# A change to a kernel

A Trainium2 kernel in raw Bass. Each change is traced through the code before it is run; then its result is given, and at the end why.

## The inputs

From the reference program:

~~~python
D_MODEL = 2048
BATCH = 1
SEQ = 256
DEPTH = 2
EPS = 1e-5
ROPE_THETA = 500000.0
BLOCK = 128
NEG_INF = -1e30
SWA_WINDOW = 128
A_Q_HEADS = 16
A_KV_HEADS = 4
A_HEAD_DIM = 64
A_Q_COLS = A_Q_HEADS * A_HEAD_DIM
A_KV_COLS = A_KV_HEADS * A_HEAD_DIM
B_WIDTH = 1024
CONV_WIDTH = 3
IN0_SPLITS = [A_Q_COLS, A_Q_COLS + A_KV_COLS, A_Q_COLS + 2 * A_KV_COLS,
              A_Q_COLS + 2 * A_KV_COLS + B_WIDTH, A_Q_COLS + 2 * A_KV_COLS + 2 * B_WIDTH]
IN0_COLS = A_Q_COLS + 2 * A_KV_COLS + 3 * B_WIDTH
MIX0_WIDTH = A_Q_COLS + B_WIDTH
C_Q_RANK = 512
C_HEADS = 16
C_HEAD_DIM = 128
IDX_HEADS = 16
IDX_HEAD_DIM = 64
INDEX_TOPK = 256
IN1_SPLITS = [C_Q_RANK, C_Q_RANK + C_HEAD_DIM, C_Q_RANK + 2 * C_HEAD_DIM,
              C_Q_RANK + 2 * C_HEAD_DIM + IDX_HEAD_DIM]
IN1_COLS = C_Q_RANK + 2 * C_HEAD_DIM + IDX_HEAD_DIM + IDX_HEADS
UQ_COLS = C_HEADS * C_HEAD_DIM + IDX_HEADS * IDX_HEAD_DIM
MIX1_WIDTH = C_HEADS * C_HEAD_DIM
PEER_HEADS = 8
PEER_N_KEYS = 128
def setup_inputs(seed: int = 0) -> dict:
    key = jax.random.key(seed)
    ks = jax.random.split(key, 24)
    f32 = jnp.float32
    def nrm(k, shape, scale):
        return jax.random.normal(k, shape, f32) * scale
    def gain(k, n):
        return 1.0 + 0.02 * jax.random.normal(k, (n,), f32)
    return {
        'x': jax.random.normal(ks[0], (BATCH, SEQ, D_MODEL), f32),
        'positions': jnp.broadcast_to(jnp.arange(SEQ, dtype=jnp.int32), (BATCH, SEQ)),
        'norm_mix0': gain(ks[1], D_MODEL),
        'w_in0': nrm(ks[2], (D_MODEL, IN0_COLS), D_MODEL ** -0.5),
        'sinks0': nrm(ks[3], (A_Q_HEADS,), 0.5),
        'conv_w0': nrm(ks[4], (CONV_WIDTH, B_WIDTH), CONV_WIDTH ** -0.5),
        'w_out0': nrm(ks[5], (MIX0_WIDTH, D_MODEL), MIX0_WIDTH ** -0.5),
        'norm_ffn0': gain(ks[6], D_MODEL),
        'peer_wq0': nrm(ks[7], (D_MODEL, PEER_HEADS * PEER_QDIM), D_MODEL ** -0.5),
        'peer_keys0': nrm(ks[8], (PEER_HEADS, 2, PEER_N_KEYS, PEER_HALF), PEER_HALF ** -0.5),
        'peer_u0': nrm(ks[9], (PEER_EXPERTS, D_MODEL), D_MODEL ** -0.5),
        'peer_v0': nrm(ks[10], (PEER_EXPERTS, D_MODEL), 0.25),
        'norm_mix1': gain(ks[11], D_MODEL),
        'w_in1': nrm(ks[12], (D_MODEL, IN1_COLS), D_MODEL ** -0.5),
        'g_qa1': gain(ks[13], C_Q_RANK),
        'w_uq1': nrm(ks[14], (C_Q_RANK, UQ_COLS), C_Q_RANK ** -0.5),
        'w_out1': nrm(ks[15], (MIX1_WIDTH, D_MODEL), MIX1_WIDTH ** -0.5),
        'norm_ffn1': gain(ks[16], D_MODEL),
        'peer_wq1': nrm(ks[17], (D_MODEL, PEER_HEADS * PEER_QDIM), D_MODEL ** -0.5),
        'peer_keys1': nrm(ks[18], (PEER_HEADS, 2, PEER_N_KEYS, PEER_HALF), PEER_HALF ** -0.5),
        'peer_u1': nrm(ks[19], (PEER_EXPERTS, D_MODEL), D_MODEL ** -0.5),
        'peer_v1': nrm(ks[20], (PEER_EXPERTS, D_MODEL), 0.25),
        'norm_final': gain(ks[21], D_MODEL),
    }
def setup_inputs(seed=0):
    import zlib
    import numpy as np
    out = dict(_drawn_inputs(seed))
    spreads = {}
    factors = {'sinks0': 3.546, 'g_qa1': 2.877, 'norm_ffn1': 3.737, 'norm_final': 2.76}
    for name, (base, spread) in spreads.items():
        noise = np.random.default_rng([zlib.crc32(name.encode()), seed]).standard_normal(out[name].shape)
        drawn = base * np.exp(spread * noise) if base else spread * noise
        out[name] = __import__('jax').numpy.asarray(drawn.astype(out[name].dtype))
    for name, factor in factors.items():
        out[name] = (out[name] * factor).astype(out[name].dtype)
    return out
~~~

## The kernel

This version passes the check below. Parts that the changes do not touch are left out, as marked.

~~~python
from contextlib import ExitStack
import numpy as np
import concourse.bass as bass
from concourse import mybir
P = 128
D = 2048
T = 256
NB = T // P
KT_ = D // P
CH = 512
EPS = 1e-5
NEG = -1e30
TAKEN = -3e38
ROPE_THETA = 500000.0
HALF_ROT = 16
CONV_COLS = 1024
Q_RANK = 512
IN1_COLS = 848
TOPK_KEYS = 64
HEADS = 16
PEER_H = 8
PEER_K = 16
NKEY = 128
SLOTS = PEER_H * PEER_K
RING = 8
WSLOTS = 4
TRANSPOSES = [("h0", 0, 8), ("qk0", 0, 6), ("keys0", 0, 4), ("h1", 0, 4), ("h1", 1, 4)] + [
    (name, b, n) for b in (0, 1) for name, n in (("h2", 4), ("cq", 1), ("qk1", 7), ("keys1", 4), ("h3", 4))]
LARGE = [("in0_qkv", 0, 6, 3), ("in0_conv", 0, 12, 0), ("out0", 0, 8, 4)]
SMALL = [("wq0", 0, 16, 4), ("out0", 1, 16, 4), ("wq0", 1, 16, 4)] + [
    (name, b, tiles, chunks) for b in (0, 1)
    for name, tiles, chunks in (("in1", 8, 2), ("uq", 6, 6), ("out1", 16, 4), ("wq1", 16, 4))]
CONV_ORDER = (2, 3, 4, 5, 0, 1)
HALVES = 2 * len(CONV_ORDER)
CONV_BESIDE = [(2, 3), (4, 5), (6,), (7,), (8,), (9,), (10,), (11,)]
NORMS = [(0, (0, 1)), (1, (0,)), (1, (1,)), (2, (0,)), (3, (0,)), (2, (1,)), (3, (1,)),
         (4, (0,)), (4, (1,))]
HEAD_OF_PLACE = [(0, 2, 1, 3), (0, 1, 2, 3)]
def ahead(table, name, b):
    return table[:[row[:2] for row in table].index((name, b))]
def tr_before(name, b=0):
    return sum(row[2] for row in ahead(TRANSPOSES, name, b))
def tiles_before(name, b=0):
    return sum(row[2] for row in ahead(LARGE if (name, b) in [r[:2] for r in LARGE] else SMALL, name, b))
def chunk_before(name, b=0):
    return sum(row[3] for row in ahead(LARGE + SMALL, name, b))
def copied_before(name, b=0):
    return sum(row[3] for row in ahead(LARGE + SMALL, name, b) if not row[0].startswith("out"))
def added_before(name, b=0):
    return 2 + sum(row[3] for row in ahead(LARGE + SMALL, name, b) if row[0].startswith("out"))
def gains_loaded(n):
    return 1 + sum(NORMS[i][0] != NORMS[i - 1][0] for i in range(1, n + 1))
def norm_before(n):
    return sum(len(blocks) for _, blocks in NORMS[:n])
def program(nc, x, positions, norm_mix0, w_in0, sinks0, conv_w0, w_out0, norm_ffn0, peer_wq0,
            peer_keys0, peer_u0, peer_v0, norm_mix1, w_in1, g_qa1, w_uq1, w_out1, norm_ffn1,
            peer_wq1, peer_keys1, peer_u1, peer_v1, norm_final, out):
    fp32 = mybir.dt.float32
    bf16 = mybir.dt.bfloat16
    u32 = mybir.dt.uint32
    i32 = mybir.dt.int32
    ALU = mybir.AluOpType
    ACT = mybir.ActivationFunctionType
    AX = mybir.AxisListType
    ctx = ExitStack()
    with ctx:
        def sb(name, shape, dt=fp32):
            return ctx.enter_context(nc.sbuf_tensor(name, shape, dt))
        def sem(name):
            return ctx.enter_context(nc.semaphore(name))
        X = sb("X", [P, NB, D])
        H = sb("H", [P, NB, D])
        HT = sb("HT", [P, KT_, T])
        MT = sb("MT", [P, KT_, T])
        PR = sb("PR", [P, 9216])
        A = sb("A", [P, 4096])
        ring = sb("ring", [P, RING, D])
# ... lines 78 to 80 left out
        KT = sb("KT", [P, 1024])
        ident = sb("ident", [P, P])
        band = sb("band", [P, T])
        keep = sb("keep", [P, T])
        VB = sb("VB", [P, NB, P])
# ... lines 86 to 102 left out
        gate = sb("gate", [P, NB, SLOTS])
# ... lines 104 to 106 left out
        wgt = sb("wgt", [P, SLOTS])
        ps = ctx.enter_context(nc.psum_tensor("ps", [P, 8 * 512], fp32))
        def flat(t):
            return t[:, :, :].rearrange("p a b -> p (a b)")
        Hf, MTf = flat(H), flat(MT)
        QKV = PR[:, 0:3072].rearrange("p (b n) -> p b n", b=NB)
        GATES = PR[:, 3072:9216].rearrange("p (g t) -> p g t", t=T)
        PKT0 = PR[:, 4096:6144].rearrange("p (g n) -> p g n", n=NKEY)
        PKN0 = Hf[:, 2048:4096].rearrange("p (g n) -> p g n", n=NKEY)
        C1, UQ = PR[:, 0:IN1_COLS], PR[:, IN1_COLS:IN1_COLS + 3072]
        PQT = PR[:, 0:2048].rearrange("p (g t) -> p g t", t=P)
        PKT1 = PR[:, 2048:4096].rearrange("p (g n) -> p g n", n=NKEY)
        IQT = PR[:, 8192:9216].rearrange("p (g t) -> p g t", t=P)
# ... lines 120 to 123 left out
        MTB = MTf.rearrange("p (b k t) -> p b k t", b=NB, t=P)
# ... lines 125 to 128 left out
        SC = [[A[:, 0:1024], A[:, 1024:2048]], [A[:, 0:1024]] * 2]
        PT = [[A[:, 2048:3072], A[:, 3072:4096]], [A[:, 1024:2048]] * 2]
        SC, PT = ([[t.rearrange("p (h k) -> p h k", h=4) for t in pair] for pair in both] for both in (SC, PT))
        IXL = A[:, 0:1024].rearrange("p (h k) -> p h k", h=4)
        ixsum = A[:, 1024:1024 + T]
        junk = kdup[:, :].bitcast(bf16)
        def inA(at, groups, n):
            return A[:, at:at + groups * n].rearrange("p (g n) -> p g n", n=n)
        top_s, top_i = inA(0, 2 * PEER_H, PEER_K), inA(256, 2 * PEER_H, PEER_K).bitcast(u32)
        best_s, best_j = inA(512, PEER_H, PEER_K), inA(640, PEER_H, PEER_K).bitcast(u32)
        gelu = A[:, 1280:1280 + SLOTS]
        half_j, half_i = inA(768, 2, SLOTS).bitcast(u32), inA(1024, 2, SLOTS)
        wring = ring[:, :, :].rearrange("p (s two) n -> p s (two n)", two=2)
        def wtile(slot):
            return wring[:, slot, :].rearrange("p (k n) -> p k n", n=CH)
        def small(t):
            return t.rearrange("p (k n) -> p k n", n=CH)
        tiles_l0 = [small(t) for t in (PR[:, 2048:4096], PR[:, 6144:8192], A[:, 2048:4096], HTf[:, 2048:4096])]
        tiles_l1 = [small(t) for t in (PR[:, 4096:6144], PR[:, 6144:8192], A[:, 2048:4096], MTf[:, 2048:4096])]
        def bank(i, n=1, w=512):
            return ps[:, i * 512:(i + n - 1) * 512 + w]
        last_h, last_x = bank(0, 4), bank(4, 4)
        x_loaded, gain_loaded, small_loaded = sem("x_loaded"), sem("gain_loaded"), sem("small_loaded")
        keys_loaded, out_stored = sem("keys_loaded"), sem("out_stored")
        w_loaded = [sem(f"w_loaded{i}") for i in range(WSLOTS)]
        w_used = sem("w_used")
        s_loaded = [sem(f"s_loaded{i}") for i in range(WSLOTS)]
        s_used = sem("s_used")
        keys1_loaded = sem("keys1_loaded")
# ... lines 158 to 174 left out
        part_read = sem("part_read")
        heads_routed = sem("heads_routed")
        landed = [sem(f"landed{i}") for i in range(RING)]
        ring_free = sem("ring_free")
        dots_saved, dots_ready, gelu_ready = sem("dots_saved"), sem("dots_ready"), sem("gelu_ready")
        lifted = sem("lifted")
        vec_step, act_step, pool_step = sem("vec_step"), sem("act_step"), sem("pool_step")
        gains = [norm_mix0, norm_ffn0, norm_mix1, norm_ffn1, norm_final]
        keys_dram = [peer_keys0, peer_keys1]
        u_dram, v_dram = [peer_u0, peer_u1], [peer_v0, peer_v1]
        def transposes(stage, b=0):
            def pack(srcs, dst):
                return [(srcs[i:i + 4], dst(i)) for i in range(0, len(srcs), 4)]
            def cols(t, n, at=0):
                return [t[:, at + k * P:at + (k + 1) * P] for k in range(n)]
            if stage == "h0":
# ... lines 191 to 214 left out
            def load_qkv_tile(n):
                sp.dma_start(wtile(n % WSLOTS), w_in0.rearrange("(h k p) n -> h p k n", h=2, p=P)
                             [n % 2][:, :, (n // 2) * CH:(n // 2 + 1) * CH]).then_inc(w_loaded[n % WSLOTS], 16)
# ... lines 218 to 228 left out
            def load_chunks(n0, w, c0, chunks):
                w = w.rearrange("(h k p) n -> h p k n", h=2, p=P)
                with sp.Fori(0, chunks // 2) as i:
                    for c in range(2):
                        for h in range(2):
                            n = n0 + 2 * c + h
                            sp.wait_ge(w_used, i * 4 + (n - WSLOTS + 1))
                            sp.dma_start(wtile(n % WSLOTS), w[h][:, :, bass.ds((i * 2 + (c0 + c)) * CH, CH)]
                                         ).then_inc(w_loaded[n % WSLOTS], 16)
            def load_gain(n):
                sp.wait_ge(h_ready, norm_before(n))
                sp.dma_start(gain[:, :], gains[NORMS[n][0]].partition_broadcast(P)).then_inc(gain_loaded, 16)
# ... lines 241 to 249 left out
            def load_quarters(name, b, w, tiles):
                w = w.rearrange("(q k p) n -> q p k n", q=4, p=P)
                n0 = tiles_before(name, b)
                with sp.Fori(0, 4) as i:
                    for q in range(4):
                        slot = (n0 + q) % WSLOTS
                        sp.wait_ge(s_used, i * 4 + (n0 + q + 1))
                        sp.dma_start(tiles[slot], w[q][:, :, bass.ds(i * CH, CH)]).then_inc(s_loaded[slot], 16)
# ... lines 258 to 290 left out
        def _(pool):
            steps = [0]
            def link(ins):
                steps[0] += 1
                ins.then_inc(pool_step, 1)
                pool.wait_ge(pool_step, steps[0])
            nc.gpsimd.iota(iota16[:, :], pattern=[[1, PEER_K]], base=0, channel_multiplier=0,
                           allow_small_or_imprecise_dtypes=True)
            nc.gpsimd.memset(ident[:, :], 0.0)
            link(nc.gpsimd.memset(band[:, :], 0.0))
            nc.gpsimd.affine_select(out=ident[:, :], in_=ident[:, :], compare_op=ALU.not_equal, fill=1.0,
                                    base=0, pattern=[[-1, P]], channel_multiplier=1)
            nc.gpsimd.affine_select(out=band[:, 0:P], in_=band[:, 0:P], compare_op=ALU.is_gt, fill=NEG,
                                    base=0, pattern=[[1, P]], channel_multiplier=-1)
            nc.gpsimd.affine_select(out=band[:, P:T], in_=band[:, P:T], compare_op=ALU.is_ge, fill=NEG,
                                    base=0, pattern=[[-1, P]], channel_multiplier=1).then_inc(consts_ready, 1)
            bg, cg, hx = (GATES[:, 8 * i:8 * i + 8, :] for i in range(3))
            tmp = Hf[:, 0:2048].rearrange("p (g t) -> p g t", t=T)
            def tap(w):
                return conv_w[:, w, :].unsqueeze(2).broadcast_to([P, 8, T])
            pool.wait_ge(small_loaded, 64)
            pool.wait_ge(half_copied, 8)
            link(nc.gpsimd.tensor_tensor(cg, cg, hx, ALU.mult))
            nc.gpsimd.tensor_tensor(hx, cg, tap(2), ALU.mult)
            link(nc.gpsimd.tensor_tensor(tmp, cg, tap(1), ALU.mult))
            link(nc.gpsimd.tensor_tensor(hx[:, :, 1:T], hx[:, :, 1:T], tmp[:, :, 0:T - 1], ALU.add))
            link(nc.gpsimd.tensor_tensor(tmp, cg, tap(0), ALU.mult))
            link(nc.gpsimd.tensor_tensor(hx[:, :, 2:T], hx[:, :, 2:T], tmp[:, :, 0:T - 2], ALU.add))
            pool.wait_ge(half_copied, HALVES)
            hx, bg = (t.rearrange("p g (b t) -> p g b t", b=NB) for t in (hx, bg))
            nc.gpsimd.tensor_tensor(MTB[:, :, 8:16, :].rearrange("p b g t -> p g b t"), hx, bg,
                                    ALU.mult).then_inc(conv_done, 1)
            pool.wait_ge(pv_done, 8)
            pool.wait_ge(conv_done, 1)
            pool.dma_start(PKN0, peer_keys0.rearrange("h c n d -> n (h c) d")).then_inc(keys_loaded, 16)
            def gather(layer, b, table, phase):
                for n in range(SLOTS):
                    if phase == 0 and n % PEER_K == 0:
                        pool.wait_ge(heads_routed, n // PEER_K + 1)
                    pool.wait_ge(ring_free, phase * SLOTS + n + 1)
                    pool.indirect_dma_start(ring[:, n % RING, :], None, table,
                                            bass.IndirectOffsetOnAxis(eidx[:, b, n:n + 1], 0)
                                            ).then_inc(landed[n % RING], 16)
            pool.wait_ge(w_used, sum(row[2] for row in LARGE))
            for layer in range(2):
                for b in range(NB):
                    if layer or b:
                        pool.wait_ge(routed, layer * NB + b + 1)
                    gather(layer, b, u_dram[layer], layer * 4 + b * 2)
                    gather(layer, b, v_dram[layer], layer * 4 + b * 2 + 1)
        @block.scalar
        def _(act):
            steps = [0]
            def link(ins):
                steps[0] += 1
                ins.then_inc(act_step, 1)
                act.wait_ge(act_step, steps[0])
            def squares(n):
                for b in NORMS[n][1]:
                    nc.scalar.activation(H[:, b, :], X[:, b, :], ACT.Square,
                                         accum_out=stat[:, 0, b:b + 1]).then_inc(sq_done, 1)
                act.wait_ge(var_ready, n + 1)
                bs = slice(NORMS[n][1][0], NORMS[n][1][-1] + 1)
                nc.scalar.activation(stat[:, 3, bs], stat[:, 2, bs], ACT.Sqrt).then_inc(root_ready, 1)
            def copy_transposes(stage, b=0):
                n0 = tr_before(stage, b)
                for n, (srcs, dst) in enumerate(transposes(stage, b)):
                    act.wait_ge(tr_done, n0 + n + 1)
                    nc.scalar.copy(dst, bank(n, w=len(srcs) * P).rearrange("p (g n) -> p g n", n=P)).then_inc(tr_copied, 1)
            def copy_queries(name, b):
                m0 = chunk_before(name, b)
                with act.Fori(0, 2) as i:
                    for c in range(2):
                        act.wait_ge(chunk_done, i * 2 + (m0 + c + 1))
                        src = bank(4 * ((m0 + c) % 2), 4).rearrange("p (g n) -> p g n", n=512)[:, :, 0:P]
                        nc.scalar.copy(PQT[:, bass.ds(i * 8 + c * 4, 4), :], src).then_inc(chunk_copied, 1)
            def exps(layer, q):
                act.wait_ge(sc_read, q + 1)
                pr, nk = q % 2, (q % 8) // 4 + 1
                s = SC[layer][pr]
                for h in range(4):
                    last = nc.scalar.activation(s[:, h, 0:nk * P], s[:, h, 0:nk * P], ACT.Exp,
                                                bias=soft[:, pr, 0, h:h + 1], accum_out=soft[:, pr, 1, h:h + 1])
                if layer == 0:
                    last = nc.scalar.activation(soft[:, pr, 3, :], soft[:, pr, 2, :], ACT.Exp)
                last.then_inc(exp_done, 1)
            def copy_out(layer, q):
                pr, b, g, nk = q % 2, (q % 8) // 4, q % 4, (q % 8) // 4 + 1
                act.wait_ge(pt_done, q + 1)
                if layer == 1 or q >= 2:
                    act.wait_ge(pv_done, q - 1 + layer)
                src = bank(2, 2).rearrange("p (h n) -> p h n", h=4)[:, :, 0:nk * P]
                nc.scalar.copy(PT[layer][pr][:, :, 0:nk * P], src).then_inc(pt_copied, 1)
                act.wait_ge(pv_done, q + 1)
                n = (2, 4)[layer]
                dst = MT1[:, 4 * g:4 * g + 4, :] if layer else MTB[:, b, 2 * g:2 * g + 2, :]
                nc.scalar.copy(dst, bank(4 + pr, w=n * P).rearrange("p (h n) -> p h n", h=n)).then_inc(pv_copied, 1)
            def gate_exp(layer, b):
                act.wait_ge(best_ready, layer * NB + b + 1)
                nc.scalar.activation(gate[:, b, :], gate[:, b, :], ACT.Exp).then_inc(gexp_done, 1)
            def gelus(layer, b):
                act.wait_ge(dots_ready, layer * NB + b + 1)
                nc.scalar.activation(gelu[:, :], dots[:, :], ACT.Gelu).then_inc(gelu_ready, 1)
            act.wait_ge(x_loaded, 32)
            squares(0)
            copy_transposes("h0")
            act.wait_ge(angles_ready, 1)
            nc.scalar.activation(sinT[:, :, :], ang[:, :, :], ACT.Sin)
            nc.scalar.activation(cosT[:, :, :], ang[:, :, :], ACT.Sin, scale=0.5).then_inc(sines_ready, 1)
            for c in range(3):
                act.wait_ge(chunk_done, c + 1)
                for b in range(NB):
                    last = nc.scalar.copy(QKV[:, b, c * CH:(c + 1) * CH], bank(4 * (c % 2) + b))
                last.then_inc(chunk_copied, 1)
            def copy_half(n):
                act.wait_ge(half_done, n + 1)
                g = 4 * CONV_ORDER[n // 2] + 2 * (n % 2)
                nc.scalar.copy(GATES[:, g:g + 2, :], bank(6 + n % 2).rearrange("p (g t) -> p g t", t=T)
                               ).then_inc(half_copied, 1)
# ... lines 410 to 419 left out
            for b in range(NB):
                act.wait_ge(chunk_added, added_before("out0", b) + 4)
                squares(1 + b)
                if b == 0:
                    copy_transposes("keys0")
                copy_transposes("h1", b)
                copy_queries("wq0", b)
                if b:
                    gelus(0, 0)
                gate_exp(0, b)
            def copy_token_chunk(m, dst, width=CH):
                act.wait_ge(chunk_done, m + 1)
                nc.scalar.copy(dst, bank(4 * (m % 2), w=width)).then_inc(chunk_copied, 1)
            for b in range(NB):
                act.wait_ge(ring_free, RING + 2 * SLOTS * (b + 1))
                squares(3 + 2 * b)
                copy_transposes("h2", b)
                m0 = chunk_before("in1", b)
                copy_token_chunk(m0, C1[:, 0:CH])
                act.wait_ge(chunk_done, m0 + 2)
                nc.scalar.copy(VB[:, b, :], bank(4 * ((m0 + 1) % 2))[:, P:2 * P])
                copy_token_chunk(m0 + 1, C1[:, CH:IN1_COLS], IN1_COLS - CH)
                act.wait_ge(chunk_copied, copied_before("uq", b))
                nc.scalar.activation(A[:, 0:CH], C1[:, 0:CH], ACT.Square,
                                     accum_out=stat[:, 0, b:b + 1]).then_inc(cq_sq, 1)
                act.wait_ge(cq_var, b + 1)
                nc.scalar.activation(stat[:, 3, b:b + 1], stat[:, 2, b:b + 1], ACT.Sqrt).then_inc(cq_root, 1)
                copy_transposes("cq", b)
# ... lines 448 to 454 left out
                gelus(b, 1 - b)
                copy_transposes("keys1", b)
                act.wait_ge(chunk_added, added_before("out1", b) + 4)
                squares(4 + 2 * b)
                copy_transposes("h3", b)
                copy_queries("wq1", b)
                gate_exp(1, b)
            act.wait_ge(routed, 4)
            for c in range(4):
                nc.scalar.copy(bank(c), H[:, 1, c * CH:(c + 1) * CH]).then_inc(lifted, 1)
            for c in range(4):
                nc.scalar.copy(bank(4 + c), X[:, 1, c * CH:(c + 1) * CH]).then_inc(lifted, 1)
            act.wait_ge(ring_free, RING + 6 * SLOTS)
            squares(7)
            gelus(1, 1)
            act.wait_ge(ring_free, RING + 8 * SLOTS)
            nc.scalar.activation(H[:, 1, :], last_x, ACT.Square, accum_out=stat[:, 0, 1:2]).then_inc(sq_done, 1)
            act.wait_ge(var_ready, 9)
            nc.scalar.activation(stat[:, 3, 1:2], stat[:, 2, 1:2], ACT.Sqrt).then_inc(root_ready, 1)
        @block.tensor
        def _(pe):
            def transpose_stage(stage, b=0):
                n0 = tr_before(stage, b)
                banks = transposes(stage, b)
                for n, (srcs, dst) in enumerate(banks):
                    for i, s in enumerate(srcs):
                        last = nc.tensor.transpose(ps[:, n * 512 + i * P:n * 512 + (i + 1) * P], s, ident[:, :])
                    last.then_inc(tr_done, 1)
                pe.wait_ge(tr_copied, n0 + len(banks))
            def chunk_ends(used, count):
                pe.wait_ge(used, count)
                pe.nop(nofuse=True).then_inc(chunk_done, 1)
            def chunk_tile(m, tile, lhs, k0, count, width=CH, tokens=None):
                for k in range(tile.shape[1]):
                    kk = k0 + k
# ... lines 490 to 499 left out
            def conv_half(n):
                n0 = tiles_before("in0_conv") + n // 2 * 2
                if n >= 2:
                    pe.wait_ge(half_copied, n - 1)
                for g in (0, 1):
                    at = (6 + n % 2) * 512 + g * T
                    for t in range(2):
                        slot = (n0 + t) % WSLOTS
                        pe.wait_ge(w_loaded[slot], 16 * ((n0 + t) // WSLOTS + 1))
                        for k in range(8):
                            c = (n % 2 * 2 + g) * P
                            last = nc.tensor.matmul(ps[:, at:at + T], wtile(slot)[:, k, c:c + P], HT[:, 8 * t + k, :],
                                                    start=(t == k == 0), stop=(t == 1 and k == 7))
                        if n % 2 and g:
                            last.then_inc(w_used, 1)
                if n % 2:
                    pe.wait_ge(w_used, n0 + 2)
                    pe.nop(nofuse=True).then_inc(half_done, 1)
                else:
                    last.then_inc(half_done, 1)
            def out0_loop():
                n0, m0, done = tiles_before("out0"), chunk_before("out0"), added_before("out0")
                with pe.Fori(0, 2) as i:
                    for c in range(2):
                        pe.wait_ge(chunk_added, i * 2 + (done + c - 1))
                        for t in range(2):
                            n = n0 + 2 * c + t
                            if t:
                                pe.wait_ge(conv_done, 1)
                            pe.wait_ge(w_loaded[n % WSLOTS], i * 16 + 16 * (n // WSLOTS + 1))
                            chunk_tile(m0 + c, wtile(n % WSLOTS), MTB[:, 0, :, :], 8 * t, KT_).then_inc(w_used, 1)
                        chunk_ends(w_used, i * 4 + (n0 + 2 * c + 2))
            def small_loop(name, b, tiles, lhs, tokens, drained, d0):
                n0, m0 = tiles_before(name, b), chunk_before(name, b)
                with pe.Fori(0, 2) as i:
                    for c in range(2):
                        pe.wait_ge(drained, i * 2 + (d0 + c - 1))
                        for t in range(4):
                            n = n0 + 4 * c + t
                            pe.wait_ge(s_loaded[n % WSLOTS], i * 32 + 16 * (n // WSLOTS + 1))
                            chunk_tile(m0 + c, tiles[n % WSLOTS], lhs, 4 * t, KT_, tokens=tokens).then_inc(s_used, 1)
                        chunk_ends(s_used, i * 8 + (WSLOTS + n0 + 4 * c + 4))
# ... lines 542 to 556 left out
            def values(layer, q):
                pr, b, g, nk = q % 2, (q % 8) // 4, q % 4, (q % 8) // 4 + 1
                pe.wait_ge(prob_ready, q + 1)
                if q >= 1:
                    pe.wait_ge(pt_copied, q)
                for i in range(4):
                    for kb in range(nk):
                        last = nc.tensor.transpose(ps[:, 1024 + i * T + kb * P:1024 + i * T + (kb + 1) * P],
                                                   SC[layer][pr][:, i, kb * P:(kb + 1) * P], ident[:, :])
                last.then_inc(pt_done, 1)
                pe.wait_ge(pt_copied, q + 1)
                if q >= 2:
                    pe.wait_ge(pv_copied, q - 1)
                for i in range(4):
                    h = 4 * g + HEAD_OF_PLACE[layer][i]
                    for kb in range(nk):
                        if layer == 0:
                            r = 64 * (h % 2)
                            c = (4 + pr) * 512 + (h % 4 // 2) * P
                            o = ps[r:r + 64, c:c + P]
                            lhs = QKV[:, kb, 1280 + g * 64:1280 + (g + 1) * 64]
                        else:
                            o = ps[:, (4 + pr) * 512 + i * P:(4 + pr) * 512 + (i + 1) * P]
                            lhs = VB[:, kb, :]
                        last = nc.tensor.matmul(o, lhs, PT[layer][pr][:, i, kb * P:(kb + 1) * P],
                                                start=(kb == 0), stop=(kb == nk - 1))
                last.then_inc(pv_done, 1)
            def attention(layer, q0, n):
                scores(layer, q0)
                for q in range(q0, q0 + n):
                    if q + 1 < q0 + n:
                        scores(layer, q + 1)
                    if layer == 0:
                        for half in CONV_BESIDE[q]:
                            conv_half(half)
                    values(layer, q)
                pe.wait_ge(pv_copied, q0 + n)
            def key_scores(keys, count):
                for g in range(2 * PEER_H):
                    last = nc.tensor.matmul(ps[:, g * NKEY:(g + 1) * NKEY], PQT[:, g, :], keys[:, g, :],
                                            start=True, stop=True)
                last.then_inc(rs_done, 1)
                pe.wait_ge(routed, count)
            def queries_and_scores():
                n, m0, c0 = tiles_before("wq0", 0), chunk_before("wq0"), copied_before("wq0")
                for c in range(4):
                    if c >= 2:
                        pe.wait_ge(part_read, c - 1)
                    for t in range(4):
                        pe.wait_ge(s_loaded[n % WSLOTS], 16 * (n // WSLOTS + 1))
                        chunk_tile(m0 + c, tiles_l0[n % WSLOTS], HT1, 4 * t, KT_, tokens=P).then_inc(s_used, 1)
                        n += 1
                    chunk_ends(s_used, WSLOTS + n)
                    pe.wait_ge(chunk_copied, c0 + c + 1)
                    for g in range(4):
                        at = 2048 * ((m0 + c) % 2) + g * NKEY
                        last = nc.tensor.matmul(ps[:, at:at + NKEY], PQT[:, 4 * c + g, :], PKT0[:, 4 * c + g, :],
                                                start=True, stop=True)
                    last.then_inc(rs_done, 1)
                pe.wait_ge(part_read, 4)
# ... lines 617 to 641 left out
            small_loop("out0", 1, tiles_l0, MTB[:, 1, :, :], None, chunk_added, added_before("out0", 1))
            pe.wait_ge(chunk_added, added_before("out0", 1) + 4)
            pe.wait_ge(h_ready, norm_before(3))
            transpose_stage("h1", 1)
            small_loop("wq0", 1, tiles_l0, HT1, P, chunk_copied, copied_before("wq0", 1))
            pe.wait_ge(chunk_copied, copied_before("wq0", 1) + 4)
            key_scores(PKT0, 2)
            for b in range(NB):
                n, m, done = tiles_before("in1", b), chunk_before("in1", b), copied_before("in1", b)
                pe.wait_ge(h_ready, norm_before(4 + 2 * b))
                transpose_stage("h2", b)
                for c, width in enumerate((CH, IN1_COLS - CH)):
                    for t in range(4):
# ... lines 655 to 687 left out
                transpose_stage("keys1", b)
                pe.wait_ge(h_ready, norm_before(5 + 2 * b))
                transpose_stage("h3", b)
                done = copied_before("wq1", b)
                small_loop("wq1", b, tiles_l1, HT1, P, chunk_copied, done)
                pe.wait_ge(chunk_copied, done + 4)
                key_scores(PKT1, 3 + b)
        @block.vector
        def _(dve):
            steps = [0]
            V = nc.vector
            def link(ins):
                steps[0] += 1
                ins.then_inc(vec_step, 1)
                dve.wait_ge(vec_step, steps[0])
            V.memset(max8[:, :], 0.0).then_inc(ring_free, RING)
            V.memset(wgt[:, :], 0.0).then_inc(chunk_added, 2)
            def inverse_root(bs, width, summed, n_sum, var, root, n):
                st = [stat[:, i, bs] for i in range(6)]
                dve.wait_ge(summed, n_sum)
                link(V.tensor_scalar(st[1], st[0], 1.0 / width, EPS, ALU.mult, ALU.add))
                V.reciprocal(st[2], st[1]).then_inc(var, 1)
                dve.wait_ge(root, n)
                link(V.tensor_tensor(st[4], st[3], st[3], ALU.mult))
                link(V.tensor_tensor(st[4], st[4], st[1], ALU.mult))
                link(V.tensor_scalar(st[4], st[4], -0.5, 1.5, ALU.mult, ALU.add))
                link(V.tensor_tensor(st[5], st[3], st[4], ALU.mult))
            def norm(n):
                blocks = NORMS[n][1]
                inverse_root(slice(blocks[0], blocks[-1] + 1), D, sq_done, norm_before(n + 1), var_ready,
                             root_ready, n + 1)
                dve.wait_ge(gain_loaded, 16 * gains_loaded(n))
                for b in blocks:
                    V.scalar_tensor_tensor(out=H[:, b, :], in0=last_x if n == 8 else X[:, b, :],
                                           scalar=stat[:, 5, b:b + 1],
                                           in1=gain[:, :], op0=ALU.mult, op1=ALU.mult).then_inc(h_ready, 1)
                dve.wait_ge(h_ready, norm_before(n + 1))
# ... lines 725 to 758 left out
            def normalise(layer, q):
                pr, nk = q % 2, (q % 8) // 4 + 1
                dve.wait_ge(exp_done, q + 1)
                den = soft[:, pr, 1, :]
                if layer == 0:
                    link(V.tensor_tensor(den, den, soft[:, pr, 3, :], ALU.add))
                link(V.reciprocal(soft[:, pr, 5, :], den))
                s = SC[layer][pr][:, :, 0:nk * P]
                V.tensor_tensor(s, s, soft[:, pr, 5, :].unsqueeze(2).broadcast_to([P, 4, nk * P]),
                                ALU.mult).then_inc(prob_ready, 1)
# ... lines 769 to 829 left out
            def gates(layer, b):
                gt = gate[:, b, :].rearrange("p (h k) -> p h k", k=PEER_K)
                dve.wait_ge(gexp_done, layer * NB + b + 1)
                link(V.reduce_sum(gsum[:, 0, :], gt, AX.X))
                link(V.reciprocal(gsum[:, 1, :], gsum[:, 0, :]))
                V.tensor_tensor(gt, gt, gsum[:, 1, :].unsqueeze(2).broadcast_to([P, PEER_H, PEER_K]),
                                ALU.mult).then_inc(routed, 1)
                dve.wait_ge(routed, layer * NB + b + 1)
            def route(layer, b):
                dve.wait_ge(rs_done, layer * NB + b + 4)
                s = ps[:, 0:2048].rearrange("p (g n) -> p g n", n=NKEY)
                rest = MTf[:, 0:2048]
                yield from experts(b, 0, PEER_H, s, rest.rearrange("p (g n) -> p g n", n=NKEY),
                                   MTf[:, 2048:4096], PR[:, 6144:8192], rest)
                yield
                gates(layer, b)
            def first_route(c):
# ... lines 847 to 857 left out
                for n in (5, 5, 3):
# ... lines 859 to 862 left out
                    yield
            def dot(b, phase, i, s, to):
                dve.wait_ge(ring_free, i * PEER_K + (phase * SLOTS + s + RING))
                dve.wait_ge(landed[s % RING], i * 32 + 16 * (phase * SLOTS // RING + s // RING + 1))
                V.tensor_tensor_reduce(out=junk, in0=ring[:, s % RING, :],
                                       in1=last_h if phase == 6 else H[:, b, :], scale=1.0, scalar=0.0,
                                       op0=ALU.mult, op1=ALU.add, accum_out=to).then_inc(ring_free, 1)
            def weigh(b, phase, i, s, weight):
                dve.wait_ge(ring_free, i * PEER_K + (phase * SLOTS + s + RING))
                dve.wait_ge(landed[s % RING], i * 32 + 16 * (phase * SLOTS // RING + s // RING + 1))
                acc = last_x if phase == 7 else X[:, b, :]
                V.scalar_tensor_tensor(out=acc, in0=ring[:, s % RING, :], scalar=weight, in1=acc,
                                       op0=ALU.mult, op1=ALU.add).then_inc(ring_free, 1)
            def expert_dots(layer, b, phase, between=None):
                o = layer * NB + b
                if between:
                    for n in range(SLOTS):
                        dot(b, phase, n // PEER_K, n % PEER_K, dots[:, n:n + 1])
                        if n % 4 == 3:
                            between(n // 4)
                else:
                    with dve.Fori(0, PEER_H) as i:
                        for s in range(PEER_K):
                            if s == 0:
                                dve.wait_ge(dots_saved, i + 1)
                                dve.nop(nofuse=True)
                            dot(b, phase, i, s, dots16[:, s:s + 1])
                        dve.wait_ge(ring_free, i * PEER_K + (phase * SLOTS + PEER_K + RING))
                        V.tensor_copy(dots[:, bass.ds(i * PEER_K, PEER_K)], dots16[:, :]).then_inc(dots_saved, 1)
                    dve.wait_ge(dots_saved, PEER_H + 1)
                dve.wait_ge(ring_free, (phase + 1) * SLOTS + RING)
                V.tensor_copy(wgt[:, 0:1], dots[:, 0:1]).then_inc(dots_ready, 1)
                dve.wait_ge(gelu_ready, o + 1)
                link(V.tensor_tensor(wgt[:, :], gelu[:, :], gate[:, b, :], ALU.mult))
            def expert_sum(b, phase, between=None):
                if between:
                    for n in range(SLOTS):
                        weigh(b, phase, n // PEER_K, n % PEER_K, wgt[:, n:n + 1])
                        if n % 4 == 3:
                            between(n // 4)
                else:
                    with dve.Fori(0, PEER_H) as i:
                        for s in range(PEER_K):
                            weigh(b, phase, i, s, wgt[:, bass.ds(i * PEER_K + s, 1)])
                dve.wait_ge(ring_free, (phase + 1) * SLOTS + RING)
            V.memset(dots16[:, :], 0.0).then_inc(dots_saved, 1)
            norm(0)
            dve.wait_ge(small_loaded, 64)
            link(V.tensor_copy(pos_f[:, :], pos_i[:, :]))
            V.tensor_copy(sinks[:, :].rearrange("p (g o e) -> p g o e", o=2, e=2),
                          sinks_in[:, :].rearrange("p (g e o) -> p g o e", o=2, e=2))
            for i in range(HALF_ROT):
# ... lines 915 to 923 left out
            for c in (c1, c2, c3):
                link(V.scalar_tensor_tensor(out=ang[:, :, :], in0=turns[:, :, :], scalar=-c, in1=ang[:, :, :],
                                            op0=ALU.mult, op1=ALU.add))
            V.tensor_scalar(ang[:, :, :], ang[:, :, :], 3.1415925, -3.1415925, ALU.min, ALU.max).then_inc(angles_ready, 1)
            dve.wait_ge(sines_ready, 1)
            link(V.tensor_tensor(cosT[:, :, :], cosT[:, :, :], cosT[:, :, :], ALU.mult))
# ... lines 930 to 954 left out
            def index_group(b, g):
                n = (b + 1) * P
                dve.wait_ge(ix_done, 4 * b + g + 1)
                src = ps[:, (g % 2) * 1024:(g % 2 + 1) * 1024].rearrange("p (h k) -> p h k", h=4)[:, :, 0:n]
                V.scalar_tensor_tensor(out=IXL[:, :, 0:n], in0=src, scalar=0.0,
                                       in1=iw[:, b, 4 * g:4 * g + 4].unsqueeze(2).broadcast_to([P, 4, n]),
                                       op0=ALU.max, op1=ALU.mult).then_inc(ix_read, 1)
                dve.wait_ge(ix_read, 4 * b + g + 1)
                link(V.reduce_sum((ixsum if g else score)[:, 0:n], IXL[:, :, 0:n].rearrange("p h k -> p k h"), AX.X))
                if g:
                    link(V.tensor_tensor(score[:, 0:n], score[:, 0:n], ixsum[:, 0:n], ALU.add))
# ... lines 966 to 974 left out
                def heads(v, dim):
                    return v.rearrange("p (b h d) -> p b h d", b=1, d=dim)
# ... lines 977 to 1007 left out
            def out_pieces(layer, b):
                m0 = chunk_before(f"out{layer}", b)
                for c in range(4):
                    dve.wait_ge(chunk_done, m0 + c + 1)
                    cols = X[:, b, c * CH:(c + 1) * CH]
                    V.tensor_tensor(cols, bank(4 * ((m0 + c) % 2)), cols, ALU.add).then_inc(chunk_added, 1)
                    yield
                dve.wait_ge(chunk_added, added_before(f"out{layer}", b) + 4)
                norm(4 + 2 * b if layer else 2)
                yield
                yield from route(layer, b)
            def block_pieces(b):
                yield from mix_pieces(b)
                yield
                yield from out_pieces(1, b)
            def paced(pieces, at, finish=True):
                def between(place):
                    if place in at:
                        next(pieces, None)
                    if finish and place == SLOTS // 4 - 1:
                        for _ in pieces:
                            pass
                return between
            MIX_AT = (0, 6, 11, 12) + tuple(range(14, 26)) + (30,)
            OUT_AT = (1, 3, 5, 6) + tuple(range(15, 21)) + (22, 23, 24, 25, 26, 28, 29)
            def first_pieces():
                for c in range(1, 4):
                    yield from first_route(c)
                yield from out_pieces(0, 1)
            pieces = first_pieces()
            expert_dots(0, 0, 0, paced(pieces, tuple(range(9)) + (12, 14, 16, 18, 19), finish=False))
            expert_sum(0, 1, paced(pieces, range(0, 26, 2)))
            for b in range(NB):
                pieces = block_pieces(b)
                expert_dots(b, 1 - b, 2 + 2 * b, paced(pieces, MIX_AT, finish=False))
                expert_sum(1 - b, 3 + 2 * b, paced(pieces, OUT_AT))
            norm(7)
            dve.wait_ge(lifted, 8)
            expert_dots(1, 1, 6)
            expert_sum(1, 7)
            norm(8)
NAMES = ["x", "positions", "norm_mix0", "w_in0", "sinks0", "conv_w0", "w_out0", "norm_ffn0", "peer_wq0",
         "peer_keys0", "peer_u0", "peer_v0", "norm_mix1", "w_in1", "g_qa1", "w_uq1", "w_out1", "norm_ffn1",
         "peer_wq1", "peer_keys1", "peer_u1", "peer_v1", "norm_final"]
def kernel(**inputs):
# ... lines 1053 to 1056 left out
    for name in NAMES:
        a = np.ascontiguousarray(inputs[name])
        arrays[f"in_{name}"] = a
        args.append(nc.dram_tensor(f"in_{name}", a.shape, mybir.dt.from_np(a.dtype), kind="ExternalInput").ap())
    args.append(nc.dram_tensor("out", (1, T, D), mybir.dt.float32, kind="ExternalOutput").ap())
# ... lines 1062 to 1065 left out
~~~

## The check

Each version is built for the chip and then run in the instruction-level simulator with its race detector on. The run must end, and the outputs must be finite and agree with the reference within bounds. A version can fail by a data race, a semaphore race, a deadlock, NaN or inf, wrong values, a read of memory that it has not written, or a refusal by the build. The simulator fills memory that was never written with NaN and refuses most reads of bytes that still belong to an earlier tile.

## Change 1, to the kernel above

~~~diff
--- before.py
+++ after.py
@@ -35,6 +35,9 @@
 CONV_BESIDE = [(2, 3), (4, 5), (6,), (7,), (8,), (9,), (10,), (11,)]
 NORMS = [(0, (0, 1)), (1, (0,)), (1, (1,)), (2, (0,)), (3, (0,)), (2, (1,)), (3, (1,)),
          (4, (0,)), (4, (1,))]
+SHARED = {1: 4, 3: 60, 5: 60}
+DVE_COLS = 1024
+DIAGS = 8
 HEAD_OF_PLACE = [(0, 2, 1, 3), (0, 1, 2, 3)]
 def ahead(table, name, b):
     return table[:[row[:2] for row in table].index((name, b))]
@@ -50,6 +53,8 @@
     return 2 + sum(row[3] for row in ahead(LARGE + SMALL, name, b) if row[0].startswith("out"))
 def gains_loaded(n):
     return 1 + sum(NORMS[i][0] != NORMS[i - 1][0] for i in range(1, n + 1))
+def shared_before(phase, n=0):
+    return sum(SLOTS - j for p, j in SHARED.items() if p < phase) + (max(n - SHARED[phase], 0) if phase in SHARED else 0)
 def norm_before(n):
     return sum(len(blocks) for _, blocks in NORMS[:n])
 def program(nc, x, positions, norm_mix0, w_in0, sinks0, conv_w0, w_out0, norm_ffn0, peer_wq0,
@@ -148,6 +153,10 @@
         def bank(i, n=1, w=512):
             return ps[:, i * 512:(i + n - 1) * 512 + w]
         last_h, last_x = bank(0, 4), bank(4, 4)
+        part = bank(4, 2)
+        diag = [t[:, at + i * P:at + (i + 1) * P] for t, at in ((KT, 512), (A, 1408)) for i in range(DIAGS // 2)]
+        def landings(phase, n):
+            return 16 * ((phase * SLOTS + n) // RING + 1)
         x_loaded, gain_loaded, small_loaded = sem("x_loaded"), sem("gain_loaded"), sem("small_loaded")
         keys_loaded, out_stored = sem("keys_loaded"), sem("out_stored")
         w_loaded = [sem(f"w_loaded{i}") for i in range(WSLOTS)]
@@ -178,6 +187,7 @@
         ring_free = sem("ring_free")
         dots_saved, dots_ready, gelu_ready = sem("dots_saved"), sem("dots_ready"), sem("gelu_ready")
         lifted = sem("lifted")
+        wgt_ready, diag_ready, pe_freed, merged = sem("wgt_ready"), sem("diag_ready"), sem("pe_freed"), sem("merged")
         vec_step, act_step, pool_step = sem("vec_step"), sem("act_step"), sem("pool_step")
         gains = [norm_mix0, norm_ffn0, norm_mix1, norm_ffn1, norm_final]
         keys_dram = [peer_keys0, peer_keys1]
@@ -328,6 +338,9 @@
                     if phase == 0 and n % PEER_K == 0:
                         pool.wait_ge(heads_routed, n // PEER_K + 1)
                     pool.wait_ge(ring_free, phase * SLOTS + n + 1)
+                    at = phase * SLOTS + n - RING
+                    if at >= 0 and shared_before(at // SLOTS, at % SLOTS + 1):
+                        pool.wait_ge(pe_freed, shared_before(at // SLOTS, at % SLOTS + 1))
                     pool.indirect_dma_start(ring[:, n % RING, :], None, table,
                                             bass.IndirectOffsetOnAxis(eidx[:, b, n:n + 1], 0)
                                             ).then_inc(landed[n % RING], 16)
@@ -391,6 +404,14 @@
             def gelus(layer, b):
                 act.wait_ge(dots_ready, layer * NB + b + 1)
                 nc.scalar.activation(gelu[:, :], dots[:, :], ACT.Gelu).then_inc(gelu_ready, 1)
+            def diagonals(phase, n0, n1):
+                act.wait_ge(wgt_ready, (phase + 1) // 2)
+                for n in range(n0, n1):
+                    k = shared_before(phase, n)
+                    if k >= DIAGS:
+                        act.wait_ge(pe_freed, k - DIAGS + 1)
+                    nc.scalar.activation(diag[k % DIAGS], ident[:, :], ACT.Identity,
+                                         scale=wgt[:, n:n + 1]).then_inc(diag_ready, 1)
             act.wait_ge(x_loaded, 32)
             squares(0)
             copy_transposes("h0")
@@ -426,12 +447,15 @@
                 copy_queries("wq0", b)
                 if b:
                     gelus(0, 0)
+                    diagonals(1, SHARED[1], 88)
                 gate_exp(0, b)
+                if b:
+                    diagonals(1, 88, SLOTS)
             def copy_token_chunk(m, dst, width=CH):
                 act.wait_ge(chunk_done, m + 1)
                 nc.scalar.copy(dst, bank(4 * (m % 2), w=width)).then_inc(chunk_copied, 1)
             for b in range(NB):
-                act.wait_ge(ring_free, RING + 2 * SLOTS * (b + 1))
+                act.wait_ge(merged, b + 1)
                 squares(3 + 2 * b)
                 copy_transposes("h2", b)
                 m0 = chunk_before("in1", b)
@@ -458,13 +482,15 @@
                 squares(4 + 2 * b)
                 copy_transposes("h3", b)
                 copy_queries("wq1", b)
+                diagonals(3 + 2 * b, SHARED[3 + 2 * b], 112)
                 gate_exp(1, b)
+                diagonals(3 + 2 * b, 112, SLOTS)
             act.wait_ge(routed, 4)
             for c in range(4):
                 nc.scalar.copy(bank(c), H[:, 1, c * CH:(c + 1) * CH]).then_inc(lifted, 1)
             for c in range(4):
                 nc.scalar.copy(bank(4 + c), X[:, 1, c * CH:(c + 1) * CH]).then_inc(lifted, 1)
-            act.wait_ge(ring_free, RING + 6 * SLOTS)
+            act.wait_ge(merged, 3)
             squares(7)
             gelus(1, 1)
             act.wait_ge(ring_free, RING + 8 * SLOTS)
@@ -591,11 +617,23 @@
                             conv_half(half)
                     values(layer, q)
                 pe.wait_ge(pv_copied, q0 + n)
-            def key_scores(keys, count):
+            def weigh_part(phase):
+                n0 = SHARED[phase]
+                for n in range(n0, SLOTS):
+                    k = shared_before(phase, n)
+                    pe.wait_ge(diag_ready, k + 1)
+                    pe.wait_ge(landed[n % RING], landings(phase, n))
+                    for c in range(2):
+                        at = DVE_COLS + c * CH
+                        last = nc.tensor.matmul(bank(4 + c), diag[k % DIAGS], ring[:, n % RING, at:at + CH],
+                                                start=(n == n0), stop=(n == SLOTS - 1))
+                    last.then_inc(pe_freed, 1)
+            def key_scores(keys, count, phase):
                 for g in range(2 * PEER_H):
                     last = nc.tensor.matmul(ps[:, g * NKEY:(g + 1) * NKEY], PQT[:, g, :], keys[:, g, :],
                                             start=True, stop=True)
                 last.then_inc(rs_done, 1)
+                weigh_part(phase)
                 pe.wait_ge(routed, count)
             def queries_and_scores():
                 n, m0, c0 = tiles_before("wq0", 0), chunk_before("wq0"), copied_before("wq0")
@@ -645,7 +683,7 @@
             transpose_stage("h1", 1)
             small_loop("wq0", 1, tiles_l0, HT1, P, chunk_copied, copied_before("wq0", 1))
             pe.wait_ge(chunk_copied, copied_before("wq0", 1) + 4)
-            key_scores(PKT0, 2)
+            key_scores(PKT0, 2, 1)
             for b in range(NB):
                 n, m, done = tiles_before("in1", b), chunk_before("in1", b), copied_before("in1", b)
                 pe.wait_ge(h_ready, norm_before(4 + 2 * b))
@@ -691,7 +729,7 @@
                 done = copied_before("wq1", b)
                 small_loop("wq1", b, tiles_l1, HT1, P, chunk_copied, done)
                 pe.wait_ge(chunk_copied, done + 4)
-                key_scores(PKT1, 3 + b)
+                key_scores(PKT1, 3 + b, 3 + 2 * b)
         @block.vector
         def _(dve):
             steps = [0]
@@ -870,8 +908,9 @@
             def weigh(b, phase, i, s, weight):
                 dve.wait_ge(ring_free, i * PEER_K + (phase * SLOTS + s + RING))
                 dve.wait_ge(landed[s % RING], i * 32 + 16 * (phase * SLOTS // RING + s // RING + 1))
-                acc = last_x if phase == 7 else X[:, b, :]
-                V.scalar_tensor_tensor(out=acc, in0=ring[:, s % RING, :], scalar=weight, in1=acc,
+                cols = DVE_COLS if i * PEER_K + s >= SHARED.get(phase, SLOTS) else D
+                acc = last_x if phase == 7 else X[:, b, 0:cols]
+                V.scalar_tensor_tensor(out=acc, in0=ring[:, s % RING, 0:cols], scalar=weight, in1=acc,
                                        op0=ALU.mult, op1=ALU.add).then_inc(ring_free, 1)
             def expert_dots(layer, b, phase, between=None):
                 o = layer * NB + b
@@ -893,7 +932,8 @@
                 dve.wait_ge(ring_free, (phase + 1) * SLOTS + RING)
                 V.tensor_copy(wgt[:, 0:1], dots[:, 0:1]).then_inc(dots_ready, 1)
                 dve.wait_ge(gelu_ready, o + 1)
-                link(V.tensor_tensor(wgt[:, :], gelu[:, :], gate[:, b, :], ALU.mult))
+                V.tensor_tensor(wgt[:, :], gelu[:, :], gate[:, b, :], ALU.mult).then_inc(wgt_ready, 1)
+                dve.wait_ge(wgt_ready, o + 1)
             def expert_sum(b, phase, between=None):
                 if between:
                     for n in range(SLOTS):
@@ -905,6 +945,11 @@
                         for s in range(PEER_K):
                             weigh(b, phase, i, s, wgt[:, bass.ds(i * PEER_K + s, 1)])
                 dve.wait_ge(ring_free, (phase + 1) * SLOTS + RING)
+                if phase in SHARED:
+                    dve.wait_ge(pe_freed, shared_before(phase, SLOTS))
+                    cols = X[:, b, DVE_COLS:D]
+                    V.tensor_tensor(cols, part, cols, ALU.add).then_inc(merged, 1)
+                    dve.wait_ge(merged, (phase + 1) // 2)
             V.memset(dots16[:, :], 0.0).then_inc(dots_saved, 1)
             norm(0)
             dve.wait_ge(small_loaded, 64)
~~~

### Trace

1. The diff, hunk by hunk.
- Constants: `SHARED = {1: 4, 3: 60, 5: 60}`, `DVE_COLS`, `DIAGS`.
- `shared_before` counts the rows that PE handles.
- `part = bank(4, 2)`; `diag` is four squares in `KT[:, 512:1024]` and four in `A[:, 1408:1920]`; `landings` is added.
- Four semaphores: `wgt_ready`, `diag_ready`, `pe_freed`, `merged`.
- Pool: `gather` also waits on `pe_freed`.
- ACT: `diagonals` reads `ident` and `wgt` and writes `diag`. It is called around `gate_exp`. Two `ring_free` waits become `merged` waits.
- PE: `weigh_part` accumulates in banks 4 and 5 after `key_scores` posts `rs_done`.
- DVE: `weigh` narrows to columns 0:1024 of the shared rows; `wgt` posts `wgt_ready`; `expert_sum` adds `part` into `X[:, b, 1024:2048]`.

2. `shared_before`. Phase 1 with n=4 gives 0, and n=127 gives 123. The phase holds 124 rows. Phase 3 with n=60 gives 124+0 and ends at 192. Phase 5 starts at 192 and ends at 260. `k % DIAGS` starts at 0, then 4, then 0. ACT and PE use the same k, so the squares agree. Row k waits for `pe_freed >= k - 7`, which is the completion of row k-8, the previous user of that square.

3. Ring reuse. Gather n of a phase refills the slot of the row eight back. For phase 1 n=12, `at` = 128+4, `shared_before(1, 5)` = 1, so it waits for one `pe_freed`. For phase 2 n=0, `at` = 248 is phase 1 n=120, so k+1 = 117. DVE's release is covered by `ring_free`, and PE's by `pe_freed`. PE waits `landings(1, 4)` = 16*(132//8+1) = 272. DVE's own wait with i=0, s=4 gives 16*(16+0+1) = 272, the same. The next landing in that slot cannot start before PE has read, so the count cannot be filled by a later DMA.

4. Does phase 1 deadlock because PE shares from row 4? DVE row 12 needs gather 12, which needs PE row 4, and PE reaches it only after `out0`, `h1` and `wq0` of block 1. Those need four out-chunks and `norm(2)` from DVE's pieces. Phase 0 paces 9+5 = 14 pieces. `first_route` shows `for n in (5, 5, 3)` with a yield, and if that is all its yields, three calls give 9, then four chunks and the norm give 5. That makes 14, so PE has what it needs before phase 1 starts. The lines inside `first_route` are partly left out, so this count rests on the visible yield. `rs_done` is posted before `weigh_part`, so a route piece waiting on it gets it.

5. Does ACT's `gate_exp` between two `diagonals` calls block? In phase 1 diagonals reach row 87, so gathers reach row 95. Pieces run at places 0, 2, ..., 24, thirteen of them. If gates is the thirteenth, at place 24 (after row 99), the one before it is at place 22 (after row 91), in time for `best_ready`. In phases 3 and 5 diagonals stop at 111, so gathers reach 119. The last thirteen entries of `OUT_AT` are 15..20, 22..26, 28, 29. Place 28 is after row 115 and place 29 after row 119. The same thirteen fit, and the norm then falls at place 6, before row 68 first needs PE row 60. `experts` is left out, so its yields are not counted directly; the spacing is consistent.

6. `wgt`. ACT waits `wgt_ready >= (phase+1)//2`: 1, 2, 3 for phases 1, 3, 5. `expert_dots` posts once per phase and waits for o+1 = 1, 2, 3, 4. The next write of `wgt[:, 0:1]` follows `dve.wait_ge(pe_freed, ...)` at the end of the sum, and each `pe_freed` follows the ACT read through `diag_ready`. No overlap there.

7. Diagonal storage in A. `gelu` is `A[:, 1280:1408]` and `half_i` ends at 1280, so routing stays below 1408. Weight tiles begin at 2048. `PT[1]` is `A[:, 1024:2048]` and does overlap. ACT writes it for block b after `act.wait_ge(merged, b + 1)`, which implies every diagonal was read. In the other direction, diagonals of phase 3 come after `wq1`, hence after the attention of that block. KT's upper half in layer 1 is decided in `transposes` and `scores`, which are left out, so no claim is made.

8. Operands. The matmul is fp32 `diag` times 512 columns of `ring`, output one bank each, `start` only at n0 per bank. The two groups lie in separate banks, so neither clears the other's bits. The merge takes one PSUM input and one SBUF input on DVE, which the Trainium skill (PSUM) allows. `ident[:, :]` scaled by a `[P, 1]` operand on ACT is legal.

9. Banks 4 and 5 at the start of each group. In phase 1 PE has waited `chunk_copied` for all `wq0` chunks, so ACT's reads are finished. Later groups have the same wait on `done + 4`. After the merge of phase 1, PE's next stage waits for `h_ready` of `norm(3)`, which DVE issues after `dve.wait_ge(merged, 1)`. Phase 3 is closed the same way by `norm(5)`.

10. Banks 4 and 5 at the end of phase 5. PE has no later stage there, but ACT does:
`act.wait_ge(routed, 4)`
`nc.scalar.copy(bank(4 + c), X[:, 1, c * CH:(c + 1) * CH]).then_inc(lifted, 1)`
and only after all eight copies `act.wait_ge(merged, 3)`. The question is what keeps the copies with c=0 and c=1 behind PE rows and behind the merge. `routed` 4 comes from `gates(1, 1)`, a piece of `block_pieces(1)`, run inside `expert_sum(0, 5)` by place 31 at the latest. The merge is issued after that loop. So `routed` does not cover it.

11. ACT's other waits before the copies. The last diagonal is row 127, k = 259, waiting for `pe_freed >= 252`. This orders PE rows only up to k = 251, row 119. Rows 120 to 127 still issue `nc.tensor.matmul(bank(4 + c), ...)`, and row 127's matmuls need only its diagonal and landing. Nothing on ACT waits for `pe_freed` 260. On the other side, nothing on PE or DVE waits for `lifted` before these accesses: `dve.wait_ge(lifted, 8)` comes after `norm(7)`, after the merge.

12. Consequence. ACT's writes of `bank(4)` and `bank(5)` have no order with PE's last eight accumulations nor with DVE's `V.tensor_tensor(cols, part, cols, ALU.add)`. The old code had no user of banks 4 and 5 in this window. By its work, ACT has eight diagonals and four bank copies between row 119 and the write of bank 4, while DVE still has about eight 1024-column rows to weigh before the merge, so an actual collision is likely too. The Trainium skill (PSUM) says two engines in one bank and quadrant at once raise a collision, and that semaphores must guard by bank. If ACT wrote first, the merge would add X of block 1 into block 0 and the merged values would be wrong, but the unordered pair is met before any output is compared.

13. Forecast. The earlier waits close by the printed lines or by consistent piece counts; the unseen piece counts and the upper half of KT leave a little room for an earlier fault. The certain fault on every schedule is the lift into banks 4 and 5 without a wait on `merged` 3. The race detector should report a data race between the scalar copy and the tensor matmul or the vector merge in phase 5.

Verdict before the run: it fails with a data race (chance of passing: 4 in 100).

### Result

The version failed with a data race.

~~~text
PsumBankConflict: PSUM bank conflict (core 0): Activation WRITE(ps) and the earlier PE WRITE(ps) both use PSUM bank 4, partitions 0-31, and nothing orders them: the earlier instruction is PE instruction #2989 and engine Activation is only synchronized with PE instructions through #2988.
Prior Instruction I-10231 :  PE Matmult wait:S[landed0]>=1536 out=[dt.float32@ps_set+2048:[[4096, 128], [1, 512]]] in=[dt.float32@ring_set+1024:[[16384, 128], [1, 512]], dt.float32@A_set+1408:[[4096, 128], [1, 128]]] start_tensor_calc=False stop_tensor_calc=False tile_size=(128, 128) tile_position=(0, 0) 
Current Instruction I-6646 : ACT TensorCopy out=[dt.float32@ps_set+2048:[[4096, 128], [1, 512]]] in=[dt.float32@X_set+2048:[[4096, 128], [1, 512]]]  update:S[lifted]++1
~~~

## Trying a fix

Steps 10 to 12 found it. PE instruction #2989 reads `diag` at A 1408 (k % 8 = 4) and waits `landed0` >= 1536, hence row 120 of phase 5, k = 252. ACT is ordered only through #2988. The lift into `bank(4)` must follow `merged` 3.

~~~diff
--- before.py
+++ after.py
@@ -489,7 +489,7 @@
             for c in range(4):
                 nc.scalar.copy(bank(c), H[:, 1, c * CH:(c + 1) * CH]).then_inc(lifted, 1)
+            act.wait_ge(merged, 3)
             for c in range(4):
                 nc.scalar.copy(bank(4 + c), X[:, 1, c * CH:(c + 1) * CH]).then_inc(lifted, 1)
-            act.wait_ge(merged, 3)
             squares(7)
             gelus(1, 1)
~~~

`merged` 3 follows `pe_freed` 260 and the read of `part`, so both accesses to banks 4 and 5 precede the second lift loop. No cycle arises: all diagonals are issued before the wait, and DVE needs `lifted` only after `norm(7)`. `squares(7)` remains behind the wait. The counts of `lifted` do not change. The left-out uses of `KT` and the unseen pieces remain the main risk of a hidden fault. Chance of passing: 87 in 100.

The patched version passed the check.

The pass confirms that the wait moved between the lift loops removes the reported race; the patched version was not run on a chip. It cures the fault, with somewhat more order than needed: the lifts into banks 6 and 7 wait too, though no printed line uses those banks in this window. The added line and the removed line form one move, tested together.

## Why change 1 failed

ACT's strongest wait on PE, for the diagonal of row 127, reaches only row 119, and `act.wait_ge(routed, 4)` covers no later row. Before the change nothing needed more, since banks 4 and 5 had no user here.

The rule, two engines ordered per PSUM bank and quadrant, comes from the message and the Trainium skill (PSUM). By that skill an overlap on a chip raises `PSUM_COLLISION` and damages data.

The trace in hindsight. The forecast before the first run was right. Steps 10 and 11 decided it.

Step 12 is false where it says "ACT has eight diagonals and four bank copies between row 119 and the write of bank 4". Only the diagonal of row 127 waits for row 119; those of rows 120 to 126 wait for rows 112 to 118. So ACT needs one diagonal and four copies after row 119, which strengthens the finding.

Steps 4 and 5 leaned on yields in `first_route` and `experts`, and step 7 left KT's upper half open; the pass of the patched version settles these doubts for the simulator.

To carry over. When a change gives PSUM banks a new accumulator, find every read or write of those banks by another engine, before or after, and compute which accumulations the waits between the two really order against it; a wait for a buffer eight rows back leaves the last eight rows unordered.
